# A change to a kernel

A Trainium2 kernel in raw Bass. Each change is traced through the code before it is run; then its result is given, and at the end why.

## The inputs

From the reference program:

~~~python
D_MODEL = 2048
BATCH = 1
SEQ = 512
DEPTH = 1
DEC_BATCH = 1
DEC_SEQ = 32
PAST_LEN = 1024
CHUNK = 64
Q_BLOCK = 128
D_MIX = D_MODEL
ATT_WIDTH = D_MIX // 2
ML_WIDTH = D_MIX - ATT_WIDTH
ATT_HEADS = 8
ATT_DV = ATT_WIDTH // ATT_HEADS
ATT_DQK = ATT_DV // 2
ML_HEADS = 8
ML_DK = ML_WIDTH // ML_HEADS
ML_DV = ML_WIDTH // ML_HEADS
CONV_W = 4
D_FF = 4 * D_MODEL
EPS = 1e-6
N_IN = 3 * ATT_WIDTH + 4 * ML_WIDTH + 2 * ML_HEADS
kernel_name = 'hymba_diffattn_mlstm_stream_step'
_drawn_inputs = setup_inputs
def setup_inputs(seed: int = 0) -> dict:
    key = jax.random.key(seed)
    ks = jax.random.split(key, 24)
    nrm = lambda kk, shape, s: s * jax.random.normal(kk, shape, jnp.float32)
    b_gates = jnp.concatenate([nrm(ks[12], (DEPTH, ML_HEADS), 0.1),
                               3.0 + nrm(ks[13], (DEPTH, ML_HEADS), 0.1)], axis=-1)
    return {
        'x_prompt': nrm(ks[0], (BATCH, SEQ, D_MODEL), 1.0),
        'x_sample': nrm(ks[1], (DEC_BATCH, DEC_SEQ, D_MODEL), 1.0),
        'cache_k': nrm(ks[2], (DEPTH, DEC_BATCH, PAST_LEN, ATT_HEADS, 2 * ATT_DQK), 1.0),
        'cache_v': nrm(ks[3], (DEPTH, DEC_BATCH, PAST_LEN, ATT_HEADS, ATT_DV), 1.0),
        'state_C': nrm(ks[4], (DEPTH, DEC_BATCH, ML_HEADS, ML_DK, ML_DV), 0.1),
        'state_n': nrm(ks[5], (DEPTH, DEC_BATCH, ML_HEADS, ML_DK), 0.1),
        'state_m': nrm(ks[6], (DEPTH, DEC_BATCH, ML_HEADS), 0.5),
        'state_conv': nrm(ks[7], (DEPTH, DEC_BATCH, CONV_W - 1, 2 * ML_WIDTH), 1.0),
        'norm1_w': 1.0 + nrm(ks[8], (DEPTH, D_MODEL), 0.02),
        'w_in': nrm(ks[9], (DEPTH, D_MODEL, N_IN), D_MODEL ** -0.5),
        'conv_w': nrm(ks[10], (DEPTH, CONV_W, 2 * ML_WIDTH), CONV_W ** -0.5),
        'conv_b': nrm(ks[11], (DEPTH, 2 * ML_WIDTH), 0.02),
        'b_gates': b_gates,
        'q_norm_w': 1.0 + nrm(ks[14], (DEPTH, ATT_DQK), 0.02),
        'k_norm_w': 1.0 + nrm(ks[15], (DEPTH, ATT_DQK), 0.02),
        'lambda_qk': nrm(ks[16], (DEPTH, 4, ATT_DQK), 0.1),
        'att_norm_w': 1.0 + nrm(ks[17], (DEPTH, ATT_DV), 0.02),
        'ml_norm_w': 1.0 + nrm(ks[18], (DEPTH, ML_DV), 0.02),
        'w_out': nrm(ks[19], (DEPTH, D_MIX, D_MODEL), D_MIX ** -0.5),
        'norm2_w': 1.0 + nrm(ks[20], (DEPTH, D_MODEL), 0.02),
        'w_up': nrm(ks[21], (DEPTH, D_MODEL, D_FF), D_MODEL ** -0.5),
        'w_down': nrm(ks[22], (DEPTH, D_FF, D_MODEL), D_FF ** -0.5),
    }
def setup_inputs(seed=0):
    import zlib
    import numpy as np
    out = dict(_drawn_inputs(seed))
    spreads = {}
    factors = {'q_norm_w': 5.559,
     'k_norm_w': 3.015,
     'att_norm_w': 5.625,
     'ml_norm_w': 8.0,
     'norm2_w': 3.427}
    for name, (base, spread) in spreads.items():
        noise = np.random.default_rng([zlib.crc32(name.encode()), seed]).standard_normal(out[name].shape)
        drawn = base * np.exp(spread * noise) if base else spread * noise
        out[name] = __import__('jax').numpy.asarray(drawn.astype(out[name].dtype))
    for name, factor in factors.items():
        out[name] = (out[name] * factor).astype(out[name].dtype)
    return out
~~~

## The kernel

This version passes the check below. Parts that the changes do not touch are left out, as marked.

~~~python
from contextlib import ExitStack
import concourse.bass as bass
from concourse import mybir
D_MODEL, SEQ, DEC, PAST = 2048, 512, 32, 1024
HEADS, DK, DQK = 8, 128, 64
D_FF = 4 * D_MODEL
CONV_W = 4
EPS = 1e-6
LAM_INIT = 0.2
P = 128
T = SEQ + DEC
HB = T // 2
KT = D_MODEL // P
NCH = SEQ // P
PER_HEAD = 7
MK, MQ, K_, Q_, V_, MV, MO = range(7)
ROUNDS = HEADS * PER_HEAD
HALF = KT // 2
PAIRS = D_FF // P // 2
OUT_PAIRS = KT // 2
STEPS = 2 * PAIRS
EARLY = KT - 2
TWICE = 10
OUT_ORDER = ([(g, kk, kk == 0, kk == EARLY - 1) for g in range(TWICE) for kk in range(EARLY)]
             + [(g, kk, kk == 0, kk == KT - 1) for g in range(TWICE, KT) for kk in range(KT)]
# ... lines 26 to 31 stand in the diff
U_OUT = U_HEAD + ROUNDS
U_END = U_OUT + KT
# ... lines 34 to 39 left out
SPLIT = [t for h in range(HEADS) for t in (h, HEADS + h)]
# ... lines 41 to 49 left out
GR = 40
# ... lines 51 to 62 left out
S_ALL = S_LQ + 4 * DQK
ACT_LINKS = 6
# ... lines 65 to 70 stand in the diff
SLOT = (0, 1, 2, 0, 1, 3, 2)
PLACE = (0, 1, 3, 4, 5, 2, 6)
# ... lines 73 to 80 left out
class Step:
    def __init__(self, first, per=0, reg=None):
        self.first, self.per, self.reg = first, per, reg
    def __add__(self, n):
        return Step(self.first + n, self.per, self.reg)
    def __mul__(self, n):
        return Step(self.first * n, self.per * n, self.reg)
    def mod(self, n):
        assert self.per % n == 0
        return self.first % n
    @property
    def v(self):
        return self.first if self.reg is None else self.reg * self.per + self.first
def build(nc, xT, wstream, wpairs, smalls, kcT, vc, c0, yT, k_out, v_out, st_out, m_out, conv_out):
# ... lines 95 to 97 left out
    with ctx:
        def sb(name, shape, dt=f32):
            return ctx.enter_context(nc.sbuf_tensor(name, shape, dt))
        def sem(name):
            return ctx.enter_context(nc.semaphore(name))
# ... lines 103 to 106 left out
        rstd = sb("rstd", [P, T])
        eps_col = sb("eps_col", [P, 1])
        with nc.sbuf_tensor("res", [P, KT, T], f32) as res:
            pass
        hid = sb("hid", [P, 2, 8, HB])
        with nc.sbuf_tensor("form_raw", [P, 7, HALF, HB], f32) as form_raw:
            pass
        with (nc.sbuf_tensor("forms_lo", [P, 7, HALF, HB], f32r) as forms_lo,
              nc.sbuf_tensor("forms_hi", [P, 7, HALF, HB], f32r) as forms_hi):
            pass
        with nc.sbuf_tensor("under_t2", [P, 11, HALF, HB], f32):
            with nc.sbuf_tensor("t2_raw", [P, HALF, HB], f32) as t2_raw:
                pass
        with nc.sbuf_tensor("under_forms", [P, F_BYTES // 4], f32):
            with (nc.sbuf_tensor("wa", [P, 4, BW], f32) as wa, nc.sbuf_tensor("ws", [P, 3, BW], f32) as ws,
                  nc.sbuf_tensor("wp_hi", [P, 4, BW], f32r) as wp_hi, nc.sbuf_tensor("wp_lo", [P, 4, BW], f32r) as wp_lo,
                  nc.sbuf_tensor("y_first", [P, HB], f32) as y_first, nc.sbuf_tensor("x_first", [P, HB], f32) as x_first,
                  nc.sbuf_tensor("cbuf", [P, 2, 2, HB], f32) as cbuf):
# ... lines 125 to 131 left out
        with nc.sbuf_tensor("sq_lo", [P, 2, T], f32r) as sq_lo:
# ... lines 133 to 136 left out
        def group(slot):
            return psum[:, 2 * slot:2 * slot + 2, 0:HB]
# ... lines 139 to 144 stand in the diff
        def form_lo_raw(i):
            return form_raw[:, LO_AT[i], :, :]
        def form_hi(i):
            return forms_hi[:, i, :, :]
        hid_dram = nc.dram_tensor("hidden_forms", [PAIRS, P, 7, HB], f32, kind="Internal").ap()
# ... lines 150 to 152 left out
        quarter_done = sem("quarter_done")
        out_taken = sem("out_taken")
# ... lines 155 to 168 left out
        def two(ap):
            return ap.rearrange("p (a b) -> p a b", a=2)
        phase_a = ExitStack()
        with phase_a:
# ... lines 173 to 183 left out
            with nc.sbuf_tensor("big_r", [P, 3, AW], f32r) as big_r:
# ... lines 185 to 212 left out
            gates = [flat(big[:, :, :])[0:GR, i * T:(i + 1) * T] for i in range(7)]
# ... lines 214 to 235 left out
            s_pt_done, s_pt_ready, s_pv_done, s_out_ready, ml_rstd, o_exp = (
                sem("s_pt_done"), sem("s_pt_ready"), sem("s_pv_done"), sem("s_out_ready"), sem("ml_rstd"), sem("o_exp"))
# ... lines 238 to 246 stand in the diff
            wa_loaded = [sem(f"wa_loaded{i}") for i in range(4)]
            s1_ready, s2_ready, s3_ready, s4_ready = sem("s1_ready"), sem("s2_ready"), sem("s3_ready"), sem("s4_ready")
            wp_hi_ready, wp_lo_ready, product_done = sem("wp_hi_ready"), sem("wp_lo_ready"), sem("product_done")
            y_copied, u_done, v_done = sem("y_copied"), sem("u_done"), sem("v_done")
            c11_done, c12_done, c21_done, c22_done = sem("c11_done"), sem("c12_done"), sem("c21_done"), sem("c22_done")
            relu_ready, squared = sem("relu_ready"), sem("squared")
            term_ready = sem("term_ready")
# ... lines 254 to 265 stand in the diff
                with eng.Fori(0, PAIRS // 2 - 2) as i:
                    pair(Step(2, 2, i))
# ... lines 268 to 270 left out
            def down_steps(eng, step):
                begin, end = OUT_PAIRS - 1, PAIRS - OUT_PAIRS - 1
# ... lines 273 to 281 left out
            def _(sp):
# ... lines 283 to 286 left out
                for k in range(2):
                    sp.dma_start(res[:, k, :], xT[:, k, :]).then_inc(x_sem(k), 16)
                    if k == 0:
                        first_quarter(0)
                for i in range(1, KT // 2):
                    sp.dma_start(res[:, 2 * i:2 * i + 2, :], xT[:, 2 * i:2 * i + 2, :]).then_inc(x_loaded[i], 16)
                    if i < 7:
                        first_quarter(i + 1)
                sp.dma_start(sm[:, S_CW:], smalls[:, S_CW:]).then_inc(smalls_loaded, 16)
                with sp.Fori(0, QUARTERS // 4 - 2) as i:
                    for q in range(4):
                        sp.wait_ge(lo_ready, i * 4 + (q + 5))
                        sp.dma_start(w_raw[:, q, :],
                                     wstream[bass.ds(i * 4 + (q + 8), 1)].rearrange("a p n -> p (a n)")
                                     ).then_inc(raw_loaded[q], 16)
                for g in range(KT, KT + TWICE):
                    t = SPLIT[g % KT]
# ... lines 304 to 311 stand in the diff
                def load_a22(p):
                    sp.wait_ge(wp_lo_ready, (p * 7 + (PLACE[5] - 6)).v)
                    load(p, A22)
                def load_a21_a11(p):
                    sp.wait_ge(s3_ready, p.v)
                    load(p, A21)
                    load(p, A11)
                def load_a12(p):
                    sp.wait_ge(s4_ready, p.v)
# ... lines 321 to 325 left out
                def load_form(i):
                    sp.wait_ge(product_done, 7 * (PAIRS - 1) + i + 1)
# ... lines 328 to 335 left out
                for par in range(2):
                    sp.wait_ge(hid_stored[par], 16 * (HALF // 2))
# ... lines 338 to 343 left out
                load_form(6)
                load_a21_a11(Step(PAIRS + 1))
# ... lines 346 to 351 stand in the diff
                def const(ins):
# ... lines 353 to 406 left out
                def prologue(h):
                    pool.wait_ge(gates_exp, 1)
                    pool.dma_start(rows_dram[0], gates[4][0:HEADS, :]).then_inc(rows_stored, 16)
                    pool.dma_start(rows_dram[1], gates[6][0:HEADS, :]).then_inc(rows_stored, 16)
# ... lines 411 to 414 left out
                def both(h, p):
                    store_head(p)
# ... lines 417 to 424 stand in the diff
                for n_ in range(EARLY, KT):
                    reload(n_)
                pool.dma_start(conv_out, conv_sb[:]).then_inc(stored, 16)
                for j in range(KT):
                    if j == 0:
                        pool.wait_ge(acc_clear, 1)
# ... lines 431 to 437 stand in the diff
                def hidden_forms(p):
                    b = p.mod(2)
                    h = hid[:, b]
                    pool.wait_ge(squared, (p * 4 + 4).v)
                    nc.gpsimd.tensor_tensor(h[:, 2, :], h[:, 0, :], h[:, 7, :], ALU.subtract).then_inc(term_ready, 1)
                    nc.gpsimd.tensor_tensor(h[:, 3, :], h[:, 7, :], h[:, 6, :], ALU.subtract).then_inc(term_ready, 1)
                    pool.wait_ge(term_ready, (p * 4 + 1).v)
                    nc.gpsimd.tensor_tensor(h[:, 1, :], h[:, 6, :], h[:, 2, :], ALU.add).then_inc(term_ready, 1)
                    pool.wait_ge(term_ready, (p * 4 + 3).v)
                    nc.gpsimd.tensor_tensor(h[:, 5, :], h[:, 4, :], h[:, 1, :], ALU.subtract).then_inc(term_ready, 1)
# ... lines 448 to 451 left out
                def load_hidden(t, first=False):
                    b = t.mod(2)
                    if not first:
                        pool.wait_ge(refill_lo, ((t + (-1)) * 3).v)
                    k = t + (HALF if t.first < PAIRS - HALF else HALF - PAIRS)
                    src = hid_dram[bass.ds(k.v, 1)].rearrange("a p f t -> p (a f) t")
                    pool.dma_start(hid[:, b, 0:7, :], src).then_inc(hid_loaded[b], 16)
# ... lines 459 to 464 stand in the diff
                        pool.wait_ge(xs_ready, KT)
                    else:
                        pool.wait_ge(added, (t * 16).v)
                    pool.dma_start(yT[:, bass.ds((o * 2 + n).v, 1), :].rearrange("p a t -> p (a t)"),
                                   cbuf[:, n, :, :].rearrange("p b t -> p (b t)"), accum_op=ALU.add).then_inc(added, 16)
# ... lines 470 to 475 left out
                for first_tile in range(0, PAIRS, OUT_PAIRS):
                    begin = first_tile + (2 if first_tile == 0 else 0)
                    end = first_tile + OUT_PAIRS - (2 if first_tile >= PAIRS - 2 * OUT_PAIRS else 0)
                    for t in range(first_tile, begin):
                        down_out(Step(t), first_tile)
# ... lines 481 to 490 stand in the diff
                    for n_, (w, x) in enumerate(((w_hi, x_hi_t), (w_hi, x_lo_t), (w_lo, x_hi_t))):
                        for half in range(2):
                            last = nc.tensor.matmul(out[0:m, half, :], w[:, w_slot, col:col + m],
# ... lines 494 to 510 stand in the diff
                def sum_rows(w, parts, bank):
                    for half in range(2):
                        for n_, src in enumerate(parts):
                            last = nc.tensor.matmul(pp[:, bank + half, 0:HB], w, src[:, half * HB:(half + 1) * HB],
# ... lines 515 to 615 left out
                def norm_sum():
# ... lines 617 to 619 left out
                def gate_columns():
# ... lines 621 to 628 left out
                def one_pass(out, w, w_slot, k, x, start, stop):
                    for half in range(2):
                        last = nc.tensor.matmul(out[:, half, :], w[:, w_slot, k * P:(k + 1) * P],
# ... lines 632 to 638 stand in the diff
                        pe.wait_ge(x_hi, t + 1)
                        pe.wait_ge(lo_ready, 2 * j + 1)
                        one_pass(gates_out, w_hi, g, k, act_hi[:, t, :], t == 0, False)
# ... lines 642 to 646 left out
                        if k == 3:
                            last_gate.then_inc(quarter_done, 1)
                        last = one_pass(out, w_hi, u, k, act_lo[:, t, :], False, t == KT - 1)
                        if k == 3:
                            last.then_inc(quarter_done, 1)
# ... lines 652 to 664 stand in the diff
                    if idx % 4 == 0:
                        pe.wait_ge(lo_ready, 4 * U_OUT + r + 1)
                    if first:
                        out = group(out_slot(g))
                        if g in (KT, KT + 1):
                            pe.wait_ge(att_rstd, HEADS)
                        else:
                            pe.wait_ge(out_taken, U_OUT + g - (1 if g < KT else 3))
                    if g == 0 or kk >= EARLY and g in (TWICE, KT):
                        pe.wait_ge(mix_lo, kk + 1)
                    t = SPLIT[kk]
                    last = passes(out, r % 4, (idx % 4) * P, P, act_hi[:, t, :], act_lo[:, t, :], first, end)
                    if idx % 4 == 3:
                        last.then_inc(quarter_done, 1)
                        i, odd = divmod(r - OUT_SHIFT, 2)
# ... lines 680 to 722 left out
            def _(act):
                def split(q):
                    if q.reg is None and q.first >= QUARTERS:
                        return
                    slot = q.mod(4)
# ... lines 728 to 739 left out
                def split_gate(q):
                    slot = q % 4
# ... lines 742 to 772 left out
                def first_rstd():
                    act.wait_ge(consts_ready, N_CONSTS)
                    rsqrt(rstd, pp[:, 0:2, 0:HB], D_MODEL, norm_done, 1, rstd_ready)
                def gates_exp_stage():
# ... lines 777 to 900 left out
                def unit(u, pieces=(None, None), begun=False):
                    q = u * 4
                    if not begun:
                        split(q + 3)
                        if pieces[0]:
                            pieces[0]()
                        split(q + 4)
                    split(q + 5)
                    if pieces[1]:
                        pieces[1]()
                    split(q + 6)
# ... lines 912 to 919 stand in the diff
                            nc.scalar.activation(g_col[0:DEC, NCH, :], pp[0:DEC, 0, 32:40], ACT.Copy)
# ... lines 921 to 923 left out
                def both(h, p):
                    stages = post(p)
                    for n_ in range(PER_HEAD):
                        if n_ == 0:
                            act.wait_ge(out_taken, (h * PER_HEAD + (U_HEAD - 1)).v)
                        unit(h * PER_HEAD + (U_HEAD + n_), pieces=stages[2 * n_:2 * n_ + 2])
# ... lines 930 to 939 stand in the diff
                    src, done, value = ((wa[:, A11, :], wa_loaded[A11], 16), (ws[:, S_2, :], s2_ready, 1),
# ... lines 941 to 944 left out
                    if not (p.reg is None and p.first == 0 and i in (0, 1, 2, 5)):
                        act.wait_ge(product_done, (p * 7 + FREE_AFTER[i]).v)
                    nc.scalar.activation(wp_hi[:, SLOT[i], :], src, ACT.Copy).then_inc(wp_hi_ready, 1)
                def split_mix(n_):
                    t = SPLIT[n_]
                    if n_ < EARLY:
# ... lines 951 to 957 stand in the diff
                    if n_ == 3:
                        split(Step(4 * U_OUT + 3))
                act.wait_ge(out_taken, U_OUT - 1)
                for r in range(4 * KT):
# ... lines 962 to 965 left out
                    i, odd = divmod(r - OUT_SHIFT, 2)
# ... lines 967 to 990 left out
                def x_form(i, part=None):
                    if part is not None:
                        ks = slice(4 * part, 4 * part + 4)
                        src = {0: res[:, HALF:, 0:HB], 1: t2_raw, 4: res[:, 0:HALF, 0:HB], 6: res[:, 0:HALF, HB:T]}.get(i)
                        src = form_lo_raw(i)[:, ks, :] if src is None else src[:, ks, :]
# ... lines 996 to 1026 left out
                def up(p):
                    first, end = p.reg is None and p.first == 0, p.reg is None and p.first == PAIRS - 1
# ... lines 1029 to 1059 left out
                def refill(t, part):
                    b, s, f = t.mod(2), t.mod(HALF), (slice(0, 3), slice(3, 5), slice(5, 7))[part]
                    act.wait_ge(product_done, ((t + PAIRS) * 7 + (3, 5, 7)[part]).v)
                    act.wait_ge(hid_loaded[b], (Step(t.first // 2 + 1, t.per // 2, t.reg) * 16).v)
                    nc.scalar.activation(forms_hi[:, f, s, :], hid[:, b, f, :], ACT.Copy
                                         ).then_inc(refill_hi, 1)
                def down(t):
                    first, end = t.reg is None and t.first == 0, t.reg is None and t.first == PAIRS - 1
# ... lines 1068 to 1087 left out
            def _(dve):
                links = [0]
                def link(ins):
                    links[0] += 1
                    ins.then_inc(dve_self, 1)
                    dve.wait_ge(dve_self, links[0])
                def split(q):
                    if q.reg is None and q.first >= QUARTERS:
                        return
                    slot = q.mod(4)
# ... lines 1098 to 1100 left out
                def split_gate(q):
                    slot = q % 4
                    dve.wait_ge(hi_ready, q + 1)
                    nc.vector.tensor_tensor(gate_lo(w_hi[:, slot, :]), gate_lo(w_raw[:, slot, :]),
                                            gate_hi(w_hi[:, slot, :].bitcast(f32)), ALU.subtract).then_inc(lo_ready, 1)
# ... lines 1106 to 1110 left out
                def x_add(k):
                    dve.wait_ge(x_sq, k + 1)
                    nc.vector.tensor_tensor(acc[:], acc[:], squares[k % 4][:], ALU.add).then_inc(x_acc, 1)
# ... lines 1114 to 1118 left out
                    for k in range(max(1, 4 * j), 4 * j + 4):
                        x_tile(k)
# ... lines 1121 to 1130 stand in the diff
                lq = sm[:, S_LQ:S_ALL].rearrange("p (a b d) -> p a b d", a=2, b=2)
                link(nc.vector.tensor_tensor(lam_p, lq[:, :, 0, :], lq[:, :, 1, :], ALU.mult))
                nc.vector.reduce_sum(lam4[:, 0:2], lam_p, axis=AX.X).then_inc(lam_sum, 1)
                dve.wait_ge(lam_exp, 1)
                link(nc.vector.scalar_tensor_tensor(out=neg_lam[:], in0=lam4[:, 3:4], scalar=-LAM_INIT, in1=lam4[:, 2:3],
                                                    op0=ALU.add, op1=ALU.subtract))
# ... lines 1137 to 1146 stand in the diff
                def gates_scan_stage():
                    z, b, g, M, m = (gates[i][0:HEADS, :] for i in (1, 3, 0, 4, 5))
                    dve.wait_ge(gates_lf, 1)
                    link(nc.vector.scalar_tensor_tensor(out=z, in0=z, scalar=0.0, in1=gates[2][0:HEADS, :],
                                                        op0=ALU.min, op1=ALU.subtract))
# ... lines 1152 to 1156 left out
                def gates_max_stage():
                    z, b, g, M, m = (gates[i][0:HEADS, :] for i in (1, 3, 0, 4, 5))
                    link(nc.vector.tensor_tensor(g, g, b, ALU.subtract))
                    for c in range(NCH + 1):
                        lo, hi = c * P, min(T, (c + 1) * P)
                        prev = 0.0 if c == 0 else (m[:, lo - 1:lo] if c < NCH else sm[0:HEADS, S_M0:S_M0 + 1])
                        link(nc.vector.tensor_tensor_scan(out=M[:, lo:hi], data0=g[:, lo:hi], data1=g[:, lo:hi],
                                                          initial=prev, op0=ALU.max, op1=ALU.max))
                        link(nc.vector.tensor_tensor(m[:, lo:hi], b[:, lo:hi], M[:, lo:hi], ALU.add))
                        nc.vector.tensor_scalar(nm_end[:, c:c + 1], M[:, hi - 1:hi], -1.0, None, ALU.mult)
# ... lines 1167 to 1175 stand in the diff
                        dve.wait_ge(qk_lo, h.v)
                    dve.wait_ge(quarter_done, (u * 4 + 4).v)
                    if n_ == V_ and not (h.reg is None and h.first == 0):
                        dve.wait_ge(kv_stored, (h * 32).v)
                    if n_ in OUTS:
                        nc.vector.tensor_tensor(two(OUTS[n_][:]), src, two(rstd[:]), ALU.mult).then_inc(out_taken, 1)
                        return
                    dst, tile = (mk_u, HEADS) if n_ == MK else (mq_u, 0)
                    c = bass.ds((h + tile).v, 1)
                    nc.vector.tensor_copy(dst[:, CS:CS + PAD], sm[:, S_SC:S_LQ].rearrange("p (c j) -> p c j", j=PAD)[:, c, :]
                                          .rearrange("p a j -> p (a j)"))
                    nc.vector.tensor_tensor(dst[:, PAD:PAD + HB], src[:, 0, :], rstd[:, 0:HB], ALU.mult)
                    nc.vector.tensor_tensor(dst[:, PAD + HB:CS], src[:, 1, 0:SEQ - HB], rstd[:, HB:SEQ], ALU.mult)
                    nc.vector.tensor_tensor(dst[:, CS + PAD:UW], src[:, 1, SEQ - HB:HB], rstd[:, SEQ:T], ALU.mult).then_inc(out_taken, 1)
                def post(p):
# ... lines 1191 to 1291 left out
                    def s6():
# ... lines 1293 to 1297 left out
                        for c in range(1, NCH):
                            src = pp[:, 1, c * (DK + 1):(c + 1) * (DK + 1)] if c < 3 else pp[:, 2, 0:DK + 1]
# ... lines 1300 to 1348 left out
                    def s12():
                        dve.wait_ge(att_rstd, (p + 1).v)
                        dve.wait_ge(comb_done, (p + 1).v)
                        nc.vector.scalar_tensor_tensor(out=res[:, bass.ds(p.v, 1), :].rearrange("p a b -> p (a b)"),
                                                       in0=att_T, scalar=an8[:], in1=tmp[1][:],
                                                       op0=ALU.mult, op1=ALU.mult).then_inc(mix_ready, 1)
                        assert k_links[0] == DVE_LINKS, k_links
                    return [s0, s0b, s1, None, s3, s4, s5, s6, s7, s8, None, s10, s11, s12]
                def unit(u, pieces=(None, None), begun=False):
                    q = u * 4
                    if not begun:
                        split(q + 3)
                        if pieces[0]:
                            pieces[0]()
                        split(q + 4)
                    split(q + 5)
                    if pieces[1]:
                        pieces[1]()
                    split(q + 6)
# ... lines 1368 to 1384 stand in the diff
                    dve.wait_ge(mix_hi, n_ + 1)
                    nc.vector.tensor_tensor(act_lo[:, t, :], res[:, t, :], act_hi[:, t, :].bitcast(f32),
                                            ALU.subtract).then_inc(mix_lo, 1)
                def wp_lo_part(p, i):
                    dve.wait_ge(wp_hi_ready, (p * 7 + (PLACE[i] + 1)).v)
                    src = (wa[:, A11, :], ws[:, S_2, :], ws[:, S_1, :], ws[:, S_3, :], wa[:, A12, :], wa[:, A22, :],
                           ws[:, S_2, :])[i]
                    nc.vector.tensor_tensor(wp_lo[:, SLOT[i], :], src, wp_hi[:, SLOT[i], :].bitcast(f32), ALU.subtract
                                            ).then_inc(wp_lo_ready, 1)
# ... lines 1394 to 1396 left out
                def sum_1(p):
                    reused(p, 2)
                    dve.wait_ge(wa_loaded[A21], ((p + 1) * 16).v)
                    dve.wait_ge(wa_loaded[A22], ((p + 1) * 16).v)
                    nc.vector.tensor_tensor(ws[:, S_1, :], wa[:, A21, :], wa[:, A22, :], ALU.add).then_inc(s1_ready, 1)
                def sum_2(p):
                    reused(p, 6)
                    dve.wait_ge(wa_loaded[A11], ((p + 1) * 16).v)
                    dve.wait_ge(s1_ready, (p + 1).v)
                    nc.vector.tensor_tensor(ws[:, S_2, :], wa[:, A11, :], ws[:, S_1, :], ALU.add).then_inc(s2_ready, 1)
                def sum_3(p):
                    reused(p, 3)
                    nc.vector.tensor_tensor(ws[:, S_3, :], wa[:, A11, :], wa[:, A21, :], ALU.add).then_inc(s3_ready, 1)
# ... lines 1410 to 1418 stand in the diff
                for r in range(4 * KT):
                    if 0 < r <= OUT_MAIN:
                        split(Step(4 * U_OUT + r + 3))
                    i, odd = divmod(r - OUT_SHIFT, 2)
                    if not odd and 0 <= i < len(stages) and stages[i]:
                        stages[i]()
                    if r == OUT_SHIFT + 2 * len(stages) - 1:
                        for n_ in range(EARLY, KT):
                            split_mix(n_)
                        nc.vector.memset(acc[:], 0.0).then_inc(acc_clear, 1)
                    for g in OUT_ENDS[r]:
# ... lines 1430 to 1436 stand in the diff
                                                ).then_inc(out_taken, 1)
                    if r >= OUT_MAIN and r < 4 * KT - 1:
                        split(Step(4 * U_OUT + r + 4))
                    if r in FIRST_SUM:
                        (sum_1, sum_2, sum_3)[FIRST_SUM[r]](Step(0))
                    if r in FIRST_LO:
                        wp_lo_part(Step(0), FIRST_LO[r])
                def form_lo_part(i, n_, src=None):
                    for part in range(2):
                        ks = slice(4 * part, 4 * part + 4)
                        dve.wait_ge(form_hi_ready, 2 * n_ + part + 1)
                        nc.vector.tensor_tensor(form_lo(i)[:, ks, :], (form_lo_raw(i) if src is None else src)[:, ks, :],
                                                form_hi(i)[:, ks, :].bitcast(f32), ALU.subtract).then_inc(form_lo_ready, 1)
# ... lines 1450 to 1460 left out
                def from_u(p):
                    if not (p.reg is None and p.first == 0):
                        dve.wait_ge(c12_done, p.v)
                    dve.wait_ge(product_done, (p * 7 + 2).v)
                    dve.wait_ge(y_copied, (p + 1).v)
                    nc.vector.tensor_tensor(x_first[:], bank_x, y_first[:], ALU.subtract).then_inc(u_done, 1)
# ... lines 1467 to 1481 left out
                def up(p):
                    first, end = p.reg is None and p.first == 0, p.reg is None and p.first == PAIRS - 1
# ... lines 1484 to 1525 left out
                def refill(t, part):
                    b, s, f = t.mod(2), t.mod(HALF), (slice(0, 3), slice(3, 5), slice(5, 7))[part]
                    dve.wait_ge(refill_hi, (t * 3 + (part + 1)).v)
                    lo = LO_AT[f.start]
# ... lines 1530 to 1538 stand in the diff
                    from_u(p)
                    wp_lo_part(p, 4)
                    sum_4(p)
                    if first:
                        form_lo_part(5, 12)
# ... lines 1544 to 1552 stand in the diff
                        dve.wait_ge(top_added, (t * 16).v)
                    c22(p)
                    wp_lo_part(p, 6)
                    if not first:
# ... lines 1557 to 1574 stand in the diff
           att_norm_w, ml_norm_w, w_out, norm2_w, w_up, w_down):
    import numpy as np
# ... lines 1577 to 1581 left out
    xT = x.T.reshape(KT, P, T).transpose(1, 0, 2)
# ... lines 1583 to 1596 left out
    first = np.stack([quarters(gate_w).reshape(-1, P, QW), w_h[0:4]], axis=1).reshape(-1, P, QW)
# ... lines 1598 to 1652 left out
~~~

## The check

Each version is built for the chip and then run in the instruction-level simulator with its race detector on. The run must end, and the outputs must be finite and agree with the reference within bounds. A version can fail by a data race, a semaphore race, a deadlock, NaN or inf, wrong values, a read of memory that it has not written, or a refusal by the build. The simulator fills memory that was never written with NaN and refuses most reads of bytes that still belong to an earlier tile. The race detector takes semaphore waits and drains, with what follows from them, as order. Queue order serves between TensorE's matmuls and transposes, except in the row-tile case below; on another engine it does not order a compute instruction's write after an earlier compute instruction's read, whatever the distance. It also counts as data races, when nothing orders them, two engines on one PSUM bank and 32-partition quadrant, reads included; two matmuls from different row tiles of one tiling mode into one bank and quadrant; and two Pool instructions in which different Q7 cores both read or both write the same 16 partitions, the cores being counted from each operand's start partition. A wait on an engine's compute instruction covers its earlier compute instructions. Most reads of SBUF or PSUM bytes last written under another tensor's name are refused, padding included.

## Change 1, to the kernel above

~~~diff
--- before.py
+++ after.py
@@ -26,6 +26,7 @@
              + [(KT + g, kk, kk == EARLY, kk == KT - 1) for g in range(TWICE) for kk in range(EARLY, KT)])
 OUT_MAIN = (len(OUT_ORDER) - TWICE * (KT - EARLY)) // 4
 OUT_SHIFT = 4
+MIX_FIRST = 3
 OUT_ENDS = [[g for i, (g, _, _, end) in enumerate(OUT_ORDER) if end and i // 4 == r] for r in range(4 * KT)]
 U_GATES = 0
 U_HEAD = 1
@@ -65,6 +66,7 @@
 N_CONSTS = 23
 BETWEEN = (4, 9, 13)
 GATE_LO = 64
+GATE_SLOT = 3
 DVE_LINKS = 21
 A11, A12, A21, A22 = range(4)
 S_1, S_2, S_3 = range(3)
@@ -139,6 +141,7 @@
         def out_slot(g):
             return (U_OUT + g) % 2 if g < KT else (2, 3, 1, 0)[g % 4]
         pp = psum[:, 4:8, :]
+        y_old = hid[:, 1, 0:4, :]
         bank_y, bank_x, bank_z = (psum[:, i, 0:HB] for i in range(3))
         def form_lo(i):
             return forms_lo[:, LO_AT[i], :, :]
@@ -238,9 +241,9 @@
             silu_den, silu_sig, o_den, o_sig = sem("silu_den"), sem("silu_sig"), sem("o_den"), sem("o_sig")
             comb_done, att_sq, att_ms_done, att_rstd = (sem("comb_done"), sem("att_sq"),
                                                                      sem("att_ms_done"), sem("att_rstd"))
-            mix_ready, mix_hi, mix_lo, x_tile_moved = sem("mix_ready"), sem("mix_hi"), sem("mix_lo"), [sem(f"x_tile_moved{t}") for t in range(KT)]
+            mix_ready, mix_hi, mix_lo, x_reloaded, x2_first_stored = sem("mix_ready"), sem("mix_hi"), sem("mix_lo"), sem("x_reloaded"), [sem(f"x2_first_stored{i}") for i in range(2)]
             dve_self, act_self, post_self, post_dve = sem("dve_self"), sem("act_self"), sem("post_self"), sem("post_dve")
-            xs_ready, x2_stored = sem("xs_ready"), [sem(f"x2_stored{i}") for i in range(2)]
+            xs_ready, yT_stored = sem("xs_ready"), [sem(f"yT_stored{i}") for i in range(2)]
             x_term = sem("x_term")
             form_hi_ready, form_lo_ready = sem("form_hi_ready"), sem("form_lo_ready")
             form_loaded = [sem(f"form_loaded{i}") for i in range(4)]
@@ -254,12 +257,11 @@
             hid_stored = [sem(f"hid_stored{i}") for i in range(2)]
             hid_loaded = [sem(f"hid_loaded{i}") for i in range(2)]
             refill_hi, refill_lo, top_added, low_added = sem("refill_hi"), sem("refill_lo"), sem("top_added"), sem("low_added")
-            def head_steps(eng, prologue, both):
+            y_loaded, y_less = sem("y_loaded"), sem("y_less")
+            def head_steps(prologue, both):
                 prologue(Step(0))
-                both(Step(1), Step(0))
-                with eng.Fori(0, HEADS // 2 - 1) as i:
-                    both(Step(2, 2, i), Step(1, 2, i))
-                    both(Step(3, 2, i), Step(2, 2, i))
+                for h in range(1, HEADS):
+                    both(Step(h), Step(h - 1))
             def up_pairs(eng, pair):
                 pair(Step(0))
                 pair(Step(1))
@@ -304,8 +306,8 @@
                     sp.wait_ge(out_taken, U_OUT + g + 1)
                     two_ago, odd = divmod((g - KT) // 2, 2)
                     if two_ago and g % 2 == 0:
-                        sp.wait_ge(x2_stored[odd], 32 * two_ago)
-                    sp.dma_start(yT[:, t, :], res[:, t, :]).then_inc(x2_stored[odd], 16)
+                        sp.wait_ge(yT_stored[odd], 32 * two_ago)
+                    sp.dma_start(yT[:, t, :], res[:, t, :]).then_inc(yT_stored[odd], 16)
                 def load(p, b):
                     sp.dma_start(wa[:, b, :], wpairs[b, bass.ds(p.v, 1)].rearrange("a p n -> p (a n)")
                                  ).then_inc(wa_loaded[b], 16)
@@ -346,6 +348,10 @@
                 load_a12(Step(PAIRS + 1))
                 with sp.Fori(0, PAIRS - 2) as i:
                     load_pair(Step(PAIRS + 2, 1, i))
+                for a, b, ready in ((1, 1, v_done), (0, 0, c11_done), (1, 0, c21_done), (0, 1, c12_done)):
+                    sp.wait_ge(ready, 2 * PAIRS)
+                    sp.dma_start(yT[:, KT - 2 + a, b * HB:(b + 1) * HB], cbuf[:, a, b, :]).then_inc(yT_stored[1], 16)
+                sp.wait_ge(yT_stored[1], 16 * (TWICE // 4 * 2 + 4))
             @block.gpsimd
             def _(pool):
                 n = [0]
@@ -417,8 +423,8 @@
                     load_head(h, False)
                 def reload(n_):
                     pool.wait_ge(mix_lo, n_ + 1)
-                    pool.dma_start(res[:, SPLIT[n_], :], xT[:, SPLIT[n_], :]).then_inc(x_tile_moved[SPLIT[n_]], 16)
-                head_steps(pool, prologue, both)
+                    pool.dma_start(res[:, SPLIT[n_], :], xT[:, SPLIT[n_], :]).then_inc(x_reloaded, 16)
+                head_steps(prologue, both)
                 for n_ in range(EARLY):
                     reload(n_)
                 store_head(Step(HEADS - 1))
@@ -431,7 +437,9 @@
                     if j < X2_FIRST:
                         t = X2_ORDER[j]
                         pool.wait_ge(out_taken, U_OUT + TWICE + j + 1)
-                        pool.dma_start(yT[:, t, :], res[:, t, :]).then_inc(x_tile_moved[t], 16)
+                        if j >= 2:
+                            pool.wait_ge(x2_first_stored[j % 2], 16 * (j // 2))
+                        pool.dma_start(yT[:, t, :], res[:, t, :]).then_inc(x2_first_stored[j % 2], 16)
                     pool.wait_ge(x_sq, KT + j + 1)
                     nc.gpsimd.tensor_tensor(acc[:], acc[:], tmp[j % 3][:], ALU.add).then_inc(x_acc, 1)
                     pool.wait_ge(x_acc, KT + j + 1)
@@ -459,6 +467,13 @@
                 for b in range(2):
                     pool.wait_ge(hid_stored[b], 16 * (PAIRS // 2))
                     load_hidden(Step(b), True)
+                def load_sums():
+                    o = OUT_PAIRS - 1
+                    pool.wait_ge(refill_lo, 3 * (PAIRS - 2))
+                    pool.wait_ge(top_added, 16 * (PAIRS - OUT_PAIRS))
+                    pool.wait_ge(low_added, 16 * (PAIRS - OUT_PAIRS))
+                    pool.dma_start(y_old, yT[:, 2 * o:2 * o + 2, :].rearrange("p a (b t) -> p (a b) t", b=2)
+                                   ).then_inc(y_loaded, 16)
                 def add_tile(t, o, n, ready, added):
                     pool.wait_ge(ready, (t + (PAIRS + 1)).v)
                     if t.reg is None and t.first == 0:
@@ -481,10 +496,12 @@
                     with pool.Fori(0, (end - begin) // 2) as i:
                         for t in range(begin, begin + 2):
                             down_out(Step(t, 2, i), first_tile)
-                    for t in range(end, first_tile + OUT_PAIRS):
+                    for t in range(end, min(first_tile + OUT_PAIRS, PAIRS - 1)):
+                        if t == PAIRS - 2:
+                            load_sums()
                         down_out(Step(t), first_tile)
-                pool.wait_ge(top_added, 16 * PAIRS)
-                pool.wait_ge(low_added, 16 * PAIRS)
+                pool.wait_ge(top_added, 16 * (PAIRS - 1))
+                pool.wait_ge(low_added, 16 * (PAIRS - 1))
             @block.tensor
             def _(pe):
                 def passes(out, w_slot, col, m, x_hi_t, x_lo_t, start, stop):
@@ -494,17 +511,17 @@
                                                     x[:, half * HB:(half + 1) * HB],
                                                     start=start and n_ == 0, stop=stop and n_ == 2)
                     return last
-                def unit(u, pieces=(None, None), taken=True, early=1):
-                    out = group(u.mod(2))
+                def unit(u, pieces=(None, None), taken=True, slot=None):
+                    out = group(u.mod(2) if slot is None else slot)
                     if taken:
-                        pe.wait_ge(out_taken, 1 if taken == "first" else (u + (-1)).v)
+                        pe.wait_ge(out_taken, 1 if slot is not None else (u + (-1)).v)
                     for q in range(4):
                         pe.wait_ge(lo_ready, (u * 4 + (q + 1)).v)
                         for k in range(4):
                             t = 4 * q + k
                             last = passes(out, q, k * P, P, act_hi[:, t, :], act_lo[:, t, :], t == 0, t == KT - 1)
                         last.then_inc(quarter_done, 1)
-                        if q == early and pieces[0]:
+                        if q == 1 and pieces[0]:
                             pieces[0]()
                         if q == 3 and pieces[1]:
                             pieces[1]()
@@ -632,7 +649,7 @@
                                                 x[:, half * HB:(half + 1) * HB], start=start, stop=stop)
                     return last
                 def first_units():
-                    gates_out, out = group(3), group(U_HEAD % 2)
+                    gates_out, out = group(GATE_SLOT), group(U_HEAD % 2)
                     for t in range(KT):
                         j, k = divmod(t, 4)
                         g, u = 2 * j % 4, (2 * j + 1) % 4
@@ -652,13 +669,13 @@
                 first_units()
                 def prologue(h):
                     for n_ in range(1, PER_HEAD):
-                        unit(Step(U_HEAD + n_), taken="first" if n_ == 2 else n_ > 2, early=2,
-                             pieces=(norm_sum if n_ == 1 else None, gate_columns if n_ == 4 else None))
+                        unit(Step(U_HEAD + n_), taken=n_ > 1, slot=GATE_SLOT if n_ == 2 else None,
+                             pieces=(None, {1: norm_sum, 4: gate_columns}.get(n_)))
                 def both(h, p):
                     pieces = post(p)
                     for n_ in range(PER_HEAD):
                         unit(h * PER_HEAD + (U_HEAD + n_), pieces=pieces[2 * n_:2 * n_ + 2])
-                head_steps(pe, prologue, both)
+                head_steps(prologue, both)
                 pieces = post(Step(HEADS - 1))
                 for idx, (g, kk, first, end) in enumerate(OUT_ORDER):
                     r = idx // 4
@@ -912,8 +929,10 @@
                 def prologue(h):
                     for n_ in range(PER_HEAD):
                         if n_:
-                            unit(Step(U_HEAD + n_), {1: (None, first_rstd), 2: (gates_exp_stage, None),
+                            unit(Step(U_HEAD + n_), {2: (gates_exp_stage, None),
                                                      3: (gates_weights_stage, None)}.get(n_, (None, None)), begun=n_ == 1)
+                        if n_ == 1:
+                            first_rstd()
                         if n_ == 5:
                             act.wait_ge(cols_done, 1)
                             nc.scalar.activation(flat(g_col[:, 0:NCH, :]), pp[:, 0, 0:32], ACT.Copy)
@@ -930,10 +949,10 @@
                 def scale(j):
                     t = X2_ORDER[j]
                     if j < X2_FIRST:
-                        act.wait_ge(x_tile_moved[t], 32)
+                        act.wait_ge(x2_first_stored[j % 2], 16 * (j // 2 + 1))
                     else:
                         n_, odd = divmod((j - X2_FIRST) // 2, 2)
-                        act.wait_ge(x2_stored[odd], 32 * (n_ + 1))
+                        act.wait_ge(yT_stored[odd], 32 * (n_ + 1))
                     nc.scalar.activation(res[:, t, :], res[:, t, :], ACT.Copy, scale=sm[:, S_N2 + t:S_N2 + t + 1]
                                          ).then_inc(xs_ready, 1)
                 def wp_split(p, i):
@@ -951,7 +970,7 @@
                         act.wait_ge(quarter_done, 4 * U_OUT - 3 + t // 4)
                     act.wait_ge(mix_ready, 2 * (t % HEADS) + 1 + (t < HEADS))
                     nc.scalar.activation(act_hi[:, t, :], res[:, t, :], ACT.Copy).then_inc(mix_hi, 1)
-                head_steps(act, prologue, both)
+                head_steps(prologue, both)
                 stages = post(Step(HEADS - 1))
                 for n_ in range(EARLY):
                     split_mix(n_)
@@ -1121,10 +1140,18 @@
                 split(Step(8))
                 split(Step(9))
                 dve.wait_ge(consts_ready, N_CONSTS)
+                def gates_taken():
+                    gates_out = group(GATE_SLOT)
+                    dve.wait_ge(quarter_done, 7)
+                    link(nc.vector.tensor_copy(two(gates[2][0:GR, :]), gates_out[GATE_LO:GATE_LO + GR]))
+                    nc.vector.tensor_tensor(two(gates[0][0:GR, :]), gates_out[0:GR], two(gates[2][0:GR, :]), ALU.add
+                                            ).then_inc(out_taken, 1)
                 for k in range(KT):
                     x_add(k)
                     if k in BETWEEN:
                         split(Step(10 + BETWEEN.index(k)))
+                    if k == BETWEEN[0]:
+                        gates_taken()
                 dve.wait_ge(smalls_loaded, 16)
                 link(nc.vector.tensor_scalar(qn8[:], sm[:, S_QN:S_QN + 1], DQK ** -0.5, None, ALU.mult))
                 link(nc.vector.tensor_scalar(an8[:], sm[:, S_AN:S_AN + 1], 1.0 - LAM_INIT, None, ALU.mult))
@@ -1137,10 +1164,7 @@
                 link(nc.vector.tensor_copy(lam_sel[32:64, :], neg_lam[32:64, :]))
                 def gates_evac():
                     dve.wait_ge(rstd_ready, 1)
-                    link(nc.vector.tensor_copy(two(gates[2][0:GR, :]), group(3)[GATE_LO:GATE_LO + GR]))
-                    link(nc.vector.tensor_tensor(two(gates[0][0:GR, :]), group(3)[0:GR], two(gates[2][0:GR, :]), ALU.add))
-                    nc.vector.tensor_tensor(gates[0][0:GR, :], gates[0][0:GR, :], rstd[0:GR, :], ALU.mult).then_inc(out_taken, 1)
-                    dve.wait_ge(out_taken, 2)
+                    link(nc.vector.tensor_tensor(gates[0][0:GR, :], gates[0][0:GR, :], rstd[0:GR, :], ALU.mult))
                     nc.vector.tensor_scalar(gates[1][0:HEADS, :], gates[0][32:GR, :], sm[32:GR, S_BG:S_BG + 1], None,
                                             ALU.add).then_inc(gates_raw, 1)
                     link(nc.vector.tensor_scalar(gates[0][0:HEADS, :], gates[0][0:HEADS, :], sm[0:HEADS, S_BG:S_BG + 1], None, ALU.add))
@@ -1167,9 +1191,9 @@
                     nc.vector.tensor_copy(m_end[:, 0:1], m[:, SEQ - 1:SEQ])
                     nc.vector.tensor_copy(m_end[:, 1:2], m[:, T - 1:T]).then_inc(gates_scan, 1)
                 OUTS = {K_: k_raw, Q_: q_raw, V_: v_T, MV: mv_T, MO: mo_T}
-                def evac(h, n_):
+                def evac(h, n_, slot=None):
                     u = h * PER_HEAD + (U_HEAD + n_)
-                    src = group(u.mod(2))
+                    src = group(u.mod(2) if slot is None else slot)
                     if n_ in (MK, MQ) and not (h.reg is None and h.first == 0):
                         dve.wait_ge(conv_ready, (h * 2).v)
                     if n_ == K_ and not (h.reg is None and h.first == 0):
@@ -1368,17 +1392,25 @@
                 def first_evacs():
                     dve.wait_ge(rstd_ready, 1)
                     evac(Step(0), 0)
+                    evac(Step(0), 1)
+                    dve.wait_ge(out_taken, 1)
                     gates_evac()
                 def prologue(h):
                     for n_ in range(PER_HEAD):
                         if n_:
-                            unit(Step(U_HEAD + n_), {1: (None, first_evacs), 2: (None, gates_scan_stage),
+                            unit(Step(U_HEAD + n_), {2: (None, gates_scan_stage),
                                                      3: (gates_max_stage, None)}.get(n_, (None, None)), begun=n_ == 1)
-                            evac(h, n_)
+                            if n_ == 1:
+                                first_evacs()
+                            else:
+                                evac(h, n_, GATE_SLOT if n_ == 2 else None)
                 def both(h, p):
                     stages = post(p)
                     for n_ in range(PER_HEAD):
                         unit(h * PER_HEAD + (U_HEAD + n_), pieces=stages[2 * n_:2 * n_ + 2])
+                        if h.first == HEADS - 1 and n_ == PER_HEAD - 1:
+                            for mix in range(MIX_FIRST):
+                                split_mix(mix)
                         evac(h, n_)
                 def split_mix(n_):
                     t = SPLIT[n_]
@@ -1410,9 +1442,9 @@
                 def sum_4(p):
                     dve.wait_ge(wp_lo_ready, (p * 7 + (PLACE[1] + 1)).v)
                     nc.vector.tensor_tensor(ws[:, S_2, :], ws[:, S_2, :], wa[:, A12, :], ALU.add).then_inc(s4_ready, 1)
-                head_steps(dve, prologue, both)
+                head_steps(prologue, both)
                 stages = post(Step(HEADS - 1))
-                for n_ in range(EARLY):
+                for n_ in range(MIX_FIRST, EARLY):
                     split_mix(n_)
                     if n_ == 3:
                         split(Step(4 * U_OUT + 3))
@@ -1430,7 +1462,7 @@
                         t = SPLIT[g % KT]
                         dve.wait_ge(quarter_done, 4 * U_OUT + r + 1)
                         if g < KT:
-                            dve.wait_ge(x_tile_moved[t], 16)
+                            dve.wait_ge(x_reloaded, 16 * KT)
                         else:
                             dve.wait_ge(out_taken, U_OUT + g - KT + 1)
                         nc.vector.tensor_tensor(two(res[:, t, :]), group(out_slot(g)), two(res[:, t, :]), ALU.add
@@ -1530,9 +1562,40 @@
                     nc.vector.tensor_tensor(forms_lo[:, lo:lo + f.stop - f.start, s, :], hid[:, b, f, :],
                                             forms_hi[:, f, s, :].bitcast(f32), ALU.subtract
                                             ).then_inc(refill_lo, 1)
+                def last_down():
+                    t, p = Step(PAIRS - 1), Step(2 * PAIRS - 1)
+                    old_11, old_12, old_21, old_22 = (y_old[:, i, :] for i in range(4))
+                    wp_lo_part(p, 3)
+                    from_u(p)
+                    wp_lo_part(p, 4)
+                    sum_4(p)
+                    refill(t + (-1), 2)
+                    dve.wait_ge(y_loaded, 16)
+                    dve.wait_ge(u_done, 2 * PAIRS)
+                    nc.vector.tensor_tensor(old_12, old_12, x_first[:], ALU.subtract)
+                    nc.vector.tensor_tensor(old_21, old_21, y_first[:], ALU.subtract)
+                    nc.vector.tensor_tensor(old_22, old_22, y_first[:], ALU.subtract).then_inc(y_less, 1)
+                    dve.wait_ge(y_less, 1)
+                    dve.wait_ge(product_done, 14 * PAIRS - 4)
+                    nc.vector.tensor_tensor(old_22, old_22, bank_z, ALU.subtract).then_inc(c22_done, 1)
+                    dve.wait_ge(c22_done, 2 * PAIRS)
+                    dve.wait_ge(top_added, 16 * (PAIRS - 1))
+                    dve.wait_ge(product_done, 14 * PAIRS - 3)
+                    nc.vector.tensor_tensor(cbuf[:, 1, 1, :], bank_x, old_22, ALU.add).then_inc(v_done, 1)
+                    wp_lo_part(p, 6)
+                    dve.wait_ge(low_added, 16 * (PAIRS - 1))
+                    dve.wait_ge(product_done, 14 * PAIRS - 2)
+                    nc.vector.tensor_tensor(cbuf[:, 0, 0, :], bank_y, old_11, ALU.add).then_inc(c11_done, 1)
+                    dve.wait_ge(product_done, 14 * PAIRS - 1)
+                    nc.vector.tensor_tensor(cbuf[:, 1, 0, :], bank_x, old_21, ALU.add).then_inc(c21_done, 1)
+                    dve.wait_ge(product_done, 14 * PAIRS)
+                    nc.vector.tensor_tensor(cbuf[:, 0, 1, :], bank_z, old_12, ALU.add).then_inc(c12_done, 1)
                 def down(t):
                     first, end = t.reg is None and t.first == 0, t.reg is None and t.first == PAIRS - 1
                     p = t + PAIRS
+                    if end:
+                        last_down()
+                        return
                     wp_lo_part(p, 3)
                     if first:
                         form_lo_part(4, 11)
@@ -1544,9 +1607,8 @@
                         form_lo_part(6, 13)
                     else:
                         refill(t + (-1), 2)
-                    if not end:
-                        sum_1(p + 1)
-                        refill(t, 0)
+                    sum_1(p + 1)
+                    refill(t, 0)
                     if first:
                         dve.wait_ge(squared, 4 * PAIRS)
                     else:
@@ -1557,18 +1619,15 @@
                         dve.wait_ge(low_added, (t * 16).v)
                     dve.wait_ge(product_done, (p * 7 + 5).v)
                     nc.vector.tensor_copy(cbuf[:, 0, 0, :], bank_y).then_inc(c11_done, 1)
-                    if not end:
-                        wp_lo_part(p + 1, 0)
-                        sum_2(p + 1)
+                    wp_lo_part(p + 1, 0)
+                    sum_2(p + 1)
                     c21(p)
-                    if not end:
-                        wp_lo_part(p + 1, 1)
-                        wp_lo_part(p + 1, 5)
-                        refill(t, 1)
+                    wp_lo_part(p + 1, 1)
+                    wp_lo_part(p + 1, 5)
+                    refill(t, 1)
                     c12(p)
-                    if not end:
-                        wp_lo_part(p + 1, 2)
-                        sum_3(p + 1)
+                    wp_lo_part(p + 1, 2)
+                    sum_3(p + 1)
                 down_steps(dve, down)
 def kernel(x_prompt, x_sample, cache_k, cache_v, state_C, state_n, state_m, state_conv,
            norm1_w, w_in, conv_w, conv_b, b_gates, q_norm_w, k_norm_w, lambda_qk,
~~~

### Trace

1. The hunks, in order.
- Constants `MIX_FIRST = 3` and `GATE_SLOT = 3`. `y_old` is a view of `hid[:, 1, 0:4, :]`.
- Semaphores: the list `x_tile_moved[t]` gives way to one `x_reloaded` plus `x2_first_stored[2]`. `x2_stored` becomes `yT_stored`. `y_loaded` and `y_less` are new.
- `head_steps` is unrolled in Python for heads 1 to 7.
- SP: four final stores of `cbuf` quarters into yT tiles 14 and 15.
- Pool: `reload` increments `x_reloaded`; the first x2 stores use two semaphores; `load_sums` fills `y_old`; `down_out` stops at t = 30.
- PE: head 0 unit n_=2 goes to slot 3 (banks 6, 7); `norm_sum` moves to after quarter 3 of unit 1.
- ACT: `first_rstd` moves after unit 1; `scale` waits on the new semaphores.
- DVE: `gates_taken` at k = 4, evac from slot 3, three `split_mix` calls moved before the last evac, a wait on `x_reloaded`, and `last_down`.

2. Slot 3 in head 0. Gates are banks 6, 7. `gates_taken` waits `quarter_done` 7. In `first_units` each j increments once for the gates and once for the unit, so the fourth gate increment is number 7. It then raises `out_taken` to 1. PE unit 2 (u=3) waits 1 before writing slot 3. MK evac gives 2, MQ gives 3, and unit 3 (u=4, slot 0) waits 3, after MQ has left slot 0. Evac n_=2 gives 4, and unit 4 (slot 1) waits 4. `first_rstd` reads `pp[:, 0:2]`, banks 4 and 5, apart from 6 and 7. Each vector instruction has one PSUM tensor input. The PSUM order closes on these counts. Whether `gates` shares bytes with `squares` is in lines left out.

3. Does `gates_taken` block the norm sum? PE needs eight low quarters for the first units. DVE has issued splits up to 10 by then, and PE waits for nothing from `x_add` before quarter 7. `norm_sum` now follows unit 1's fourth quarter, which needs `lo_ready` 12; DVE gives splits 11 to 14 before `first_evacs` waits `rstd_ready`. No cycle. The `gates[0]` result is read after `dve.wait_ge(out_taken, 1)`, and the later link covers the multiply by `rstd`.

4. The moved `split_mix` calls. U_OUT = 57. ACT's split of tile 0 waits `quarter_done` 4·57−3 = 225, tile 8 waits 227, tile 1 waits 225. PE reaches 227 in unit 56 without the evac of unit 56, since its slot was released by earlier evacs. DVE waits `mix_hi`, which follows ACT's wait, so PE has finished with the matching `act_lo` tiles. `range(MIX_FIRST, EARLY)` still meets n_ == 3. Closed.

5. Reload counting. KT = 16 and EARLY = 14. Pool runs `reload(0)` to `reload(13)`, each beginning `pool.wait_ge(mix_lo, n_ + 1)`. Each DMA adds 16 to `x_reloaded`, so these give 224. After `store_head(Step(HEADS - 1))` come `reload(14)` and `reload(15)`, waiting `mix_lo` 15 and 16. Only these two bring the count to 256.

6. Who raises `mix_lo` to 15 and 16? DVE's `split_mix(14)` and `split_mix(15)`. In the output loop these stand under `if r == OUT_SHIFT + 2 * len(stages) - 1`. The stage list has 14 entries (s0, s0b, s1, None, s3 to s8, None, s10, s11, s12). So r = 4 + 28 − 1 = 31.

7. Does DVE need `x_reloaded` before r = 31? `OUT_ORDER` starts with g = 0, kk = 0 to 13, and `end` is true at kk = 13, index 13. 13 // 4 = 3, so `OUT_ENDS[3]` holds g = 0. g = 1 ends at index 27, r = 6; g = 2 at index 41, r = 10. At r = 3 DVE executes, for g = 0 < KT, `dve.wait_ge(x_reloaded, 16 * KT)`, which asks for 256. At that point it has run split_mix 0 to 13 only, so `mix_lo` is 14.

8. Can another path supply the last 32? The only printed increment of `x_reloaded` is in `reload`, and the name is new in this change. Pool sits in `reload(14)` on `mix_lo` ≥ 15, or earlier in `store_head`, if that needs head 7 stages DVE has not run (they begin at r = 4). DVE's queue is in order, so it cannot pass r = 3 to reach r = 31. The Trainium skill's page on debugging hangs lists an unsatisfiable set of semaphore waits among the usual causes. The former line waited `x_tile_moved[t]` at 16 for t = SPLIT[0] = 0 alone, which `reload(0)` supplies. The cycle is fixed by the program, whatever the timing: DVE waits for Pool's 256, Pool waits for DVE's fifteenth `mix_lo`.

9. Remaining x2 stores. SP puts ten stores on `yT_stored`: six on [0], four on [1]. The final wait is 16·(2·2+4) = 128, matching four old and four new stores. `x2_first_stored` allows one store in flight per semaphore, and `scale` waits 16·(j//2+1), which matches.

10. `last_down`. `load_sums` waits `refill_lo` 90, that is, t = 29 wholly refilled, which frees odd slot 1. It waits both add counts at 384, covering t = 23, the previous accumulation into pair 7. `y_less` orders the three subtractions, and `c22_done` 64 orders `old_22`. Product counts 444 to 448 are products 3 to 7 of p = 63. The `top_added` wait stands before the row 1 write and the `low_added` wait before row 0, the same pairing as in `down`. Whether the hidden part of `down_out` also loads slot 1 at t = 30, and whether the signs match the hidden c functions, is left out. Execution would not reach this part.

11. Weighing. The prologue, slot and early mix changes close on their counts. The fault at r = 3 is met before the up and down phases and happens on every schedule. The forecast is a hang: DVE stays at `x_reloaded` ≥ 256 with at most 224 arrived, Pool cannot issue the last two reloads, and PE, ACT and SP stop behind them.

Verdict before the run: it deadlocks (chance of passing: 3 in 100).

### Result

The version deadlocked.

~~~text
DeadlockException: Deadlock detected!
simulate(): machine quiescent with 21 timeline(s) still parked — deadlock:
  core 0 I-11858: parked on SemWait { wait: SyncWait { sync_type: semaphore, id: 149, ant_name: Some("conv_ready"), wait_mode: sem_ge_imm, wait_value: Some(15), wait_reg: None }, receive_overhead_ns: 8 }
  core 0 I-15295: parked on SemWait { wait: SyncWait { sync_type: semaphore, id: 197, ant_name: Some("x_reloaded"), wait_mode: sem_ge_imm, wait_value: Some(256), wait_reg: None }, receive_overhead_ns: 7 }
[cut]
~~~

## Trying a fix

Steps 7 and 8 found this fault. The message's `x_reloaded` wait for 256 is the line `dve.wait_ge(x_reloaded, 16 * KT)`. The parked `conv_ready` 15 is likely head 7's unfinished work. Group g needs all reloads only from `EARLY` on; earlier groups need 224.

~~~diff
--- before.py
+++ after.py
@@ -1463,5 +1463,5 @@
                         dve.wait_ge(quarter_done, 4 * U_OUT + r + 1)
                         if g < KT:
-                            dve.wait_ge(x_reloaded, 16 * KT)
+                            dve.wait_ge(x_reloaded, 16 * (EARLY if g < EARLY else KT))
                         else:
                             dve.wait_ge(out_taken, U_OUT + g - KT + 1)
~~~

Pool issues fourteen reloads before `store_head`, so 224 arrives at r = 3. The last two reloads wait for `mix_lo` 15 and 16, raised at r = 31 after that wait; their increments therefore follow all the counted ones, and later waits for 224 stay race-free. Groups 14 and 15 wait for 256 at r = 54 and later. The risk is a fault hidden until now, in `last_down`, the left-out part of `down_out`, or bytes shared by `gates`. Chance of passing: 82 in 100.

The patched version passed the check.

The run confirms that the `x_reloaded` cycle is gone and that the checks found no race in the shared count; the patched version was not run on a chip. The patch cures the fault. The 224 comes from the shared count, not from the data: g = 0 reads only tile 0, which `reload(0)` fills. Fourteen reloads may be in flight on one semaphore, so a smaller count would not tell which of them has landed. A semaphore per tile, as before the change, lets each group wait for its own reload alone. No other hunk was tested alone.

## Why change 1 failed

The deciding rule comes from the code: a wait must not need an increment that can come only after its own engine has passed that wait. Here Pool's last two reloads raise `x_reloaded`, but they wait for `mix_lo` increments that stand behind the wait in DVE's queue. Before the change each tile had its own `x_tile_moved[t]`, and DVE waited for only the reload of the tile that it was about to add to. A chip would hang too (not run), as the debugging-hangs page describes unsatisfiable waits.

The trace in hindsight. The forecast was right, and steps 5 to 8 decided it. The deadlock settles the cycle. The patched version, which keeps the other hunks, settles for the simulator the doubts of steps 2 and 10 that rested on left-out lines: the bytes of `gates`, the hidden part of `down_out` and the signs in `last_down`. Step 8's remark on `store_head` stays unsettled, as its lines are left out.

To carry over. When per-tile semaphores are merged into one and the wait becomes the full total, find the first trip that meets the wait and check that every increment in the total can be issued before the waiting engine goes on.
